# A change to a kernel

A Trainium2 kernel in raw Bass. Each change is traced through the code before it is run; then its result is given, and at the end why.

## The inputs

From the reference program:

~~~python
D_MODEL = 1024
BATCH = 1
SEQ = 256
DEPTH = 2
ATTN_HEAD_DIM = 64
ATTN_HEADS = D_MODEL // 256
ATTN_V_DIM = 2 * ATTN_HEAD_DIM
ATTN_QK_WIDTH = ATTN_HEADS * 2 * ATTN_HEAD_DIM
ATTN_V_WIDTH = ATTN_HEADS * ATTN_V_DIM
Q_BLOCK = 128
ROPE_THETA = 10000.0
SSM_GROUP_CH = 16
SSM_GROUPS = D_MODEL // 32
SSM_WIDTH = SSM_GROUPS * SSM_GROUP_CH
SSM_STATE = 64
SSM_DT_MIN = 1e-3
SSM_DT_MAX = 1e-1
N_BRANCHES = 2
OFF_K = ATTN_QK_WIDTH
OFF_V = OFF_K + ATTN_QK_WIDTH
OFF_U = OFF_V + ATTN_V_WIDTH
OFF_G = OFF_U + SSM_WIDTH
IN_WIDTH = OFF_G + N_BRANCHES * D_MODEL
D_FF = 256 * ((8 * D_MODEL // 3 + 255) // 256)
N_EXPERTS = 8
TOP_K = 2
MOE_BLOCK = 256
RMS_EPS = 1e-6
kernel_name = "hybrid_diffattn_s5_moe_encoder"
_drawn_inputs = setup_inputs
def setup_inputs(seed: int = 0) -> dict:
    key = jax.random.key(seed)
    ks = iter(jax.random.split(key, 40))
    f32 = jnp.float32
    n_dense = (DEPTH + 1) // 2
    n_moe = DEPTH // 2
    def nrm(shape, scale):
        return jax.random.normal(next(ks), shape, f32) * scale
    def gain(shape):
        return 1.0 + nrm(shape, 0.02)
    ssm_p = (DEPTH, 2, SSM_GROUPS, SSM_STATE)
    n_idx = jnp.arange(SSM_STATE, dtype=f32)
    return {
        "x": nrm((BATCH, SEQ, D_MODEL), 1.0),
        "norm_mix": gain((DEPTH, D_MODEL)),
        "w_in": nrm((DEPTH, D_MODEL, IN_WIDTH), D_MODEL ** -0.5),
        "attn_lambda": nrm((DEPTH, 4, ATTN_HEAD_DIM), 0.1),
        "attn_subln": gain((DEPTH, ATTN_V_DIM)),
        "ssm_lam_re": -0.5 + nrm(ssm_p, 0.01),
        "ssm_lam_im": math.pi * n_idx + nrm(ssm_p, 0.01),
        "ssm_log_dt": jax.random.uniform(next(ks), (DEPTH, 2, SSM_GROUPS), f32,
                                         math.log(SSM_DT_MIN), math.log(SSM_DT_MAX)),
        "ssm_b_re": nrm((DEPTH, 2, SSM_GROUPS, SSM_STATE, SSM_GROUP_CH), (2 * SSM_GROUP_CH) ** -0.5),
        "ssm_b_im": nrm((DEPTH, 2, SSM_GROUPS, SSM_STATE, SSM_GROUP_CH), (2 * SSM_GROUP_CH) ** -0.5),
        "ssm_c_re": nrm((DEPTH, 2, SSM_GROUPS, SSM_GROUP_CH, SSM_STATE), (2 * SSM_STATE) ** -0.5),
        "ssm_c_im": nrm((DEPTH, 2, SSM_GROUPS, SSM_GROUP_CH, SSM_STATE), (2 * SSM_STATE) ** -0.5),
        "ssm_d": nrm((DEPTH, SSM_WIDTH), 1.0),
        "w_glu": nrm((DEPTH, SSM_WIDTH, SSM_WIDTH), SSM_WIDTH ** -0.5),
        "w_branch": nrm((DEPTH, N_BRANCHES, ATTN_V_WIDTH, D_MODEL), ATTN_V_WIDTH ** -0.5),
        "w_out": nrm((DEPTH, D_MODEL, D_MODEL), D_MODEL ** -0.5),
        "norm_ffn": gain((DEPTH, D_MODEL)),
        "ffn_w1": nrm((n_dense, D_MODEL, D_FF), D_MODEL ** -0.5),
        "ffn_w3": nrm((n_dense, D_MODEL, D_FF), D_MODEL ** -0.5),
        "ffn_w2": nrm((n_dense, D_FF, D_MODEL), D_FF ** -0.5),
        "moe_router": nrm((n_moe, D_MODEL, N_EXPERTS), D_MODEL ** -0.5),
        "moe_w1": nrm((n_moe, N_EXPERTS, D_MODEL, D_FF), D_MODEL ** -0.5),
        "moe_w3": nrm((n_moe, N_EXPERTS, D_MODEL, D_FF), D_MODEL ** -0.5),
        "moe_w2": nrm((n_moe, N_EXPERTS, D_FF, D_MODEL), D_FF ** -0.5),
        "norm_final": gain((D_MODEL,)),
    }
def setup_inputs(seed=0):
    import zlib
    import numpy as np
    out = dict(_drawn_inputs(seed))
    spreads = {}
    factors = {}
    for name, (base, spread) in spreads.items():
        noise = np.random.default_rng([zlib.crc32(name.encode()), seed]).standard_normal(out[name].shape)
        drawn = base * np.exp(spread * noise) if base else spread * noise
        out[name] = __import__('jax').numpy.asarray(drawn.astype(out[name].dtype))
    for name, factor in factors.items():
        out[name] = (out[name] * factor).astype(out[name].dtype)
    return out
~~~

## The kernel

This version passes the check below. Parts that the changes do not touch are left out, as marked.

~~~python
import math
import concourse.bass as bass
from concourse import mybir
from contextlib import ExitStack
P = 128
SEQ, D = 256, 1024
TH = SEQ // P
KD = D // P
HEADS, HD = 4, 64
WA = HEADS * 2 * HD
NGATE = 2
IN_WIDTH = 4 * WA + NGATE * D
# ... lines 13 to 15 left out
PAIRS, GC, NS = 16, 16, 64
# ... lines 17 to 20 left out
FC = 256
NCH = D_FF // FC
MIX_TILES, FFN_TILES = 25, 3 * NCH
# ... lines 24 to 27 left out
C_ID, C_TRI, C_ONE, C_IOTA, C_SEL, C_COS, C_SIN = 0, 128, 256, 384, 512, 640, 768
C_ROW, C_SLOT, C_END = 896, 898, 899
GROUPS = (0, 2, 1, 3)
B_TURNS = (6, 7, 0, 1, 2, 3, 4, 5)
# ... lines 32 to 70 left out
class Order:
    def __init__(self, eng, sem):
        self.eng, self.sem, self.n, self.turn, self.per = eng, sem, 0, None, 0
    def step(self, ins):
        ins.then_inc(self.sem, 1)
        self.n += 1
        self.eng.wait_ge(self.sem, self.n if self.turn is None else self.turn * self.per + self.n)
    def loop(self, turn, per):
        self.turn, self.per, self.start = turn, per, self.n
    def end(self, trips=None):
# ... lines 81 to 84 left out
def build(nc, x, norm_mix, w_in, attn_lambda, attn_subln, ssm_lam_re, ssm_lam_im, ssm_log_dt, ssm_b_re, ssm_b_im,
# ... lines 86 to 89 left out
    MUL, ADD, SUB = ALU.mult, ALU.add, ALU.subtract
    ctx = ExitStack()
    with ctx:
        def sb(name, shape, dt=f32):
            return ctx.enter_context(nc.sbuf_tensor(name, shape, dt))
        def sem(name):
            return ctx.enter_context(nc.semaphore(name))
# ... lines 97 to 109 left out
        cst = sb("cst", [P, C_END])
        par = sb("par", [P, 7, 64])
        subln = sb("subln", [P, 2, P])
        small = sb("small", [P, 128])
        with nc.sbuf_tensor("php_last", [P, 256], f32) as php_last:
# ... lines 115 to 126 left out
        ident = cst[:, C_ID:C_ID + P]
# ... lines 128 to 131 left out
        def area(start, size):
            return ssm[:, start:start + size]
        bbt = area(0, 4096).rearrange("p (q d r s) -> p q d r s", q=PAIRS, d=2, r=2)
        cblk = area(4096, 4096).rearrange("p (r q i h) -> p r q i h", r=2, q=PAIRS, i=8)
        ut4 = area(8192, 1024).rearrange("p (q c) -> p q c", q=PAIRS)
        cbm = area(9216, 1024).rearrange("p (q c) -> p q c", q=PAIRS)
        w1t = area(10240, 1024).rearrange("p (r j c) -> p r j c", r=2, c=16)
        w16t = area(11264, 128).rearrange("p (r j c) -> p r j c", r=2, c=2)
        TMP, LOOP = 11520, 11392
# ... lines 141 to 150 left out
        braw, bbar = powers(area(0, 1024)), powers(area(TMP + 2048, 1024))
        bt = [powers(area(1024 + 1024 * i, 1024)) for i in range(2)]
        pt = [powers(area(c0, 1024)) for c0 in (14592, TMP)]
        craw = [area(c0, 1024).rearrange("p (i a s) -> p i a s", i=8, a=2) for c0 in (8192, TMP + 1024)]
# ... lines 155 to 157 left out
        kdiag = area(LOOP + 1792, 256).rearrange("p (q h) -> p q h", q=PAIRS)
# ... lines 159 to 166 left out
        def c_power(k):
            return whole(cblk[:, :, :, k:8 - k:7 - 2 * k, :])
        banks = [ctx.enter_context(nc.psum_tensor(f"bank{i}", [P, 512], f32)) for i in range(8)]
        PJ, PY, PV, TR = banks[0:2], banks[2:4], banks[4:6], banks[6:8]
        raw_full = [sem(f"raw_full{i}") for i in range(RAWS)]
        hi_ready, lo_ready, tile_used = sem("hi_ready"), sem("lo_ready"), sem("tile_used")
        loads, x_in = sem("loads"), sem("x_in")
# ... lines 174 to 180 stand in the diff
        tr_free = [sem("tr_free0"), sem("tr_free1")]
        at_hi_ready, at_lo_ready = sem("at_hi_ready"), sem("at_lo_ready")
# ... lines 183 to 185 left out
        act_par, dve_par = sem("act_par"), sem("dve_par")
        rot_ready = sem("rot_ready")
        v_ready = sem("v_ready")
        braw_full = sem("braw_full")
# ... lines 190 to 228 left out
        def moe_full_value(j, turn):
            s = moe_slot(j)
            base = raw_uses(s, T_MOE) if s < 3 else 0
            first = min(i for i in range(FFN_TILES) if moe_slot(i) == s)
# ... lines 233 to 238 left out
        def row(i, n=1):
            return gflat[0:64, i * P:(i + n) * P]
        lamv = gflat[:, 4 * P:8 * P].rearrange("p (l a b c) -> p l a b c", l=2, a=2, b=2)
        lamp = gflat[:, 26 * P:28 * P].rearrange("p (j c) -> p j c", c=HD)
        R_LR, R_LI, R_DT, R_EDT, R_lr, R_li, R_k, R_red, R_er, R_sn, R_sh, R_t, R_u, R_den, R_am = (
            0, 1, 2, 3, 8, 9, 10, 11, 12, 13, 14, 15, 23, 24, 25)
        PACK = 16
        A_RE, A_IM, CO_RE, CO_IM, COS, SIN, RAD4 = range(7)
# ... lines 247 to 270 left out
        def wait_read(eng, name):
            s, v = free_at[name]
            eng.wait_ge(s, v)
        def wait_turn(eng, name):
            eng.wait_ge(tr_full, TURN[name] + 1)
# ... lines 276 to 312 left out
        ht_rows_hi = ht_hi[:, :, :].rearrange("p f s -> p (f s)").rearrange("p (f s) -> p f s", s=P)
        ht_rows_lo = ht_lo[:, :, :].rearrange("p f s -> p (f s)").rearrange("p (f s) -> p f s", s=P)
# ... lines 315 to 321 stand in the diff
        row_tmp = small[:, 80:81]
        y_rows = u_flat
        Y_START = 16 * 3
        comb_banks = (TR[0], TR[1], PV[0], PV[1])
        def phase_product(tt, dst, m, r1, r16):
            return tt(dst.rearrange("p (j a c) -> p j a c", j=4, a=2),
                      w1t[:, r1, 4 * m:4 * m + 4, :].unsqueeze(2).broadcast_to([P, 4, 2, 16]),
                      w16t[:, r16, 4 * m:4 * m + 4, :].unsqueeze(3).broadcast_to([P, 4, 2, 16]), MUL)
# ... lines 330 to 332 left out
        def product(tt, own, dst, src, j0, re, im, temps, conj):
            def num(i, q0, q1):
                n = par[:, i, j0 + 2 * q0:j0 + 2 * q1].rearrange("p (q d) -> p q d", d=2)
                return n.unsqueeze(3).broadcast_to([P, q1 - q0, 2, GC])
            def source(r, q0, q1):
                return next(aps[r][:, q0 - a:q1 - a] for a, b, aps in src if a <= q0 and q1 <= b)
            t1, t2 = temps
            for q0, q1, _ in dst:
                for r in range(2):
                    tt(t1[:, r, q0:q1], source(r, q0, q1), num(re, q0, q1), MUL)
                for r in range(2):
                    last = tt(t2[:, r, q0:q1], source(1 - r, q0, q1), num(im, q0, q1), MUL)
            own.step(last)
            for q0, q1, aps in dst:
# ... lines 347 to 353 stand in the diff
            sq = [squares[:, 64 * i:64 * i + 64].rearrange("p (r j) -> p r j", r=2) for i in range(2)]
            def small_t(t, n):
                return t[:, 0:64 * n].rearrange("p (r j n) -> p r j n", r=2, j=32)
            def cmul(out_re, out_im, a, a_swapped, b_re, b_im, s1, s2):
                tt(s1, a, b_re, MUL)
                own.step(tt(s2, a_swapped, b_im, MUL))
                tt(out_re, s1[:, 0], s2[:, 0], SUB)
                own.step(tt(out_im, s1[:, 1], s2[:, 1], ADD))
            def square(dst, src):
# ... lines 363 to 381 stand in the diff
            if c == 0:
                return len(FIRST_TILES) - 1
# ... lines 384 to 392 left out
        def _(sp):
            sp.dma_start(cst[:, C_ID:C_ID + P], consts[:, C_ID:C_ID + P]).then_inc(ident_in, 16)
# ... lines 395 to 397 left out
            def load(slot, parts):
                for dst, src in parts:
                    sp.dma_start(dst, src).then_inc(raw_full[slot], 16)
            def split_k(slot, w, k0, c0, n):
                kk = TW // n
                dst = raw[:, slot, :].rearrange("p (k c) -> p k c", c=n)
                src = w[k0 * P:(k0 + kk) * P, c0:c0 + n].rearrange("(k p) c -> p k c", p=P)
# ... lines 405 to 432 left out
            def inner_moves(l):
                sp.wait_ge(kc_ready, 2 * (l + 1))
                for half in range(2):
                    for g in range(2):
                        for i in range(4):
                            r0, s0 = 64 * g + GC * i, 64 * g + 32 * half
                            sp.dma_start(cbm[r0:r0 + GC, 8 * half:8 * half + 8, :],
                                         kc[s0:s0 + GC, :, GC * (3 - i):GC * (3 - i) + 64]).then_inc(cbm_in, 16)
            def mixer(l):
                t = T_MIX[l]
                for n in (W_IN_COLUMN[name] for name in W_IN_ORDER[l]):
                    for kh in range(2):
                        static_tile(t, lambda s: split_k(s, w_in[l, :, :], 4 * kh, 512 * n, 512))
                        t += 1
                        if t == 2:
                            sp.dma_start(cst[:, C_TRI:C_END], consts[:, C_TRI:C_END]).then_inc(loads, 16)
# ... lines 449 to 467 left out
            with sp.Fori(0, NCH - 1) as c:
                for i, (kind, ahead) in enumerate((("a", 1), ("b", 1), ("c", 0))):
# ... lines 470 to 475 left out
                    else:
                        k0 = 0 if kind == "a" else 4
                        dst = raw[:, slot, :].rearrange("p (k w c) -> p k w c", w=2, c=FC)
                        for j, w in enumerate((f1, f3)):
                            src = w[k0 * P:(k0 + 4) * P, bass.ds(c * FC + FC, FC)].rearrange("(k p) c -> p k c", p=P)
                            sp.dma_start(dst[:, :, j, :], src).then_inc(raw_full[slot], 16)
# ... lines 482 to 514 left out
        def _(pe):
            def mm(o, a, b, start, stop):
                return pe.matmul(o, a, b, start=start, stop=stop)
# ... lines 518 to 526 left out
            def transposes(name, sources):
                bank = open_turn(name)
                for i, src in enumerate(sources):
                    rows = src.shape[0]
                    last = pe.transpose(bank[:, i * rows:(i + 1) * rows], src, ident[0:rows, 0:rows])
                last.then_inc(tr_full, 1)
            def proj(t, l, i, k0, first, last, between=None, rows=None):
                pe.wait_ge(lo_ready, t + 1)
                s = t % SPLITS
                for th in range(TH):
                    if rows is not None:
                        pe.wait_ge(at_lo_ready, at_count(l, rows[0], 2 * th + rows[1]))
                    if first and i == PJ_PER_LAYER - 1:
                        pe.wait_ge(x_added, 8 * l + th + 1)
                    elif first and i > 0:
                        pe.wait_ge(pj_free[th], pj_read(l, i - 1))
                    for k in range(4):
                        m = three(PJ[th][:, :], at_hi[:, k0 + k, th * P:(th + 1) * P], at_lo[:, k0 + k, th * P:(th + 1) * P],
                                  hi[:, s, k * 512:(k + 1) * 512], lo[:, s, k * 512:(k + 1) * 512],
                                  first and k == 0, last and k == 3)
                    if last and th == 0:
                        m.then_inc(pj0_full, 1)
                    if between is not None and th == 0:
                        between()
                m.then_inc(tile_used, 1)
# ... lines 552 to 561 left out
            def s5_in(l, m):
# ... lines 563 to 566 left out
                for e in range(2):
                    for d in range(2):
                        for r in range(2):
                            for g in range(2):
                                rows = slice(64 * g, 64 * g + 64)
# ... lines 572 to 574 left out
            def s5_out(l, m):
# ... lines 576 to 580 left out
                for e in range(2):
                    q = 2 * m + e
                    o = PY[q // 8][:, (q % 8) * 64:(q % 8) * 64 + 64]
                    for d in range(2):
                        for r in range(2):
                            for g in range(2):
                                rows = slice(64 * g, 64 * g + 64)
                                states = xs[rows, r, e, 0:64] if d == 0 else xs[rows, r, e, 66:130]
                                mm(o[rows, :], cblk[rows, r, q, 4 * d:4 * d + 4, :].rearrange("p i h -> p (i h)"), states,
                                   d + r == 0, False)
                    for g in range(2):
                        rows = slice(64 * g, 64 * g + 64)
                        last = mm(o[rows, :], cbm[rows, q, :], ut4[rows, q, :], False, True)
                last.then_inc(y_done, 1)
            def inner(l):
# ... lines 596 to 603 stand in the diff
                    for half in range(2):
                        for g in range(2):
# ... lines 606 to 612 stand in the diff
                            for r in range(2):
# ... lines 614 to 622 stand in the diff
                for th in range(TH):
                    for j in range(2):
                        i = 2 * j + th
                        for q4 in range(4):
                            o = PV[th][32 * q4:32 * q4 + 32, :].rearrange("p (k j c) -> p k j c", k=4, j=2)
                            m = mm(o[:, :, j, :], cst[:, C_SEL + 32 * i:C_SEL + 32 * i + 32],
# ... lines 629 to 642 stand in the diff
                if c == 0:
                    open_turn((l, "sc", j))
                else:
                    pe.wait_ge(half_scores, 8 * l + j + 1)
                mm(bank[:, c * SEQ:(c + 1) * SEQ], q_t[c * HD:(c + 1) * HD, h, th * P:(th + 1) * P],
# ... lines 648 to 654 left out
            def head_out(l, j):
                bank, h = TR[TURN[(l, "o", j)] % 2], j // 2
                pe.wait_ge(wt_ready, 8 * l + j + 1)
                for i in range(2):
                    m = mm(bank[:, 2 * P:3 * P], wdiff_t[:, i, :], vreg[:, i, h * P:(h + 1) * P], i == 0, i == 1)
                m.then_inc(tr_full, 1)
            def mixer(l):
                t = T_MIX[l]
                norm_t(l, "x", 0)
                proj(t, l, 0, 0, True, False, lambda: norm_t(l, "x", 1), rows=("x", 0))
                pe.wait_ge(at_lo_ready, at_count(l, "x", 3))
# ... lines 666 to 676 stand in the diff
                    bank = open_turn((l, "u", g))
                    for q in range(8):
                        for g2 in range(2):
                            for j in range(2):
                                r0, rows = 64 * g2 + 32 * j, slice(64 * j, 64 * j + 64)
                                m = mm(bank[r0:r0 + 32, 64 * q:64 * q + 64],
                                       u_rows[rows, 2 * (8 * g + q) + g2, :, :].rearrange("p t c -> p (t c)"),
                                       ident[rows, rows], True, True)
# ... lines 685 to 696 left out
                for g in B_TURNS:
                    bank = open_turn((l, "b", g))
                    for i in range(8):
                        q, d, r = 2 * g + i // 4, i // 2 % 2, i % 2
                        for g2 in range(2):
                            rows = slice(64 * g2, 64 * g2 + 64)
                            src = bpre[rows, r, q, 4 * d:4 * d + 4, :] if q < 12 else bpre_end[r][rows, q - 12, 4 * d:4 * d + 4, :]
# ... lines 704 to 710 left out
                wait_read(pe, (l, "b", B_TURNS[-2]))
                wait_read(pe, (l, "b", B_TURNS[-1]))
# ... lines 713 to 968 left out
        def _(act):
# ... lines 970 to 978 left out
            def split_static(t):
                s = raw_slot(t)
                split(t, raw_full[s], 32 * (raw_uses(s, t) + 1), raw[:, s, :], t % SPLITS, t >= SPLITS)
            def at_part(l, kind, g, k0, kn, c0, scale=1.0):
                bank = wait_turn(act, (l, kind, g))
                act.activation(at_hi[:, k0:k0 + kn, c0:c0 + P], bank[:, 0:kn * P].rearrange("p (k c) -> p k c", k=kn),
                               ACT.Copy, scale=scale).then_inc(at_hi_ready, 1)
            def squares(n, added=None):
# ... lines 987 to 993 left out
            def roots(stage):
                act.wait_ge(var_ready, stage + 1)
# ... lines 996 to 998 left out
            def load_gain(src):
                act.dma_start(a_flat, src.partition_broadcast(P)).then_inc(gain_in, 16)
            def evac(name, dst, bank_cols=512):
                bank = wait_turn(act, name)
                act.activation(dst, bank[:, 0:bank_cols], ACT.Copy).then_inc(tr_free[TURN[name] % 2], 1)
            def from_pj(l, i, tile, dst, func, scale=1.0, view=None):
                for th in range(TH):
# ... lines 1006 to 1009 left out
                    src = PJ[th][:, :] if view is None else view(PJ[th][:, :])
                    factor = scale(th) if callable(scale) else scale
                    act.activation(dst(th), src, func, scale=factor).then_inc(pj_free[th], 1)
# ... lines 1013 to 1018 left out
            def scale_second(l, j):
                act.wait_ge(factor_ready, 8 * l + j + 1)
                act.activation(second, TR[TURN[(l, "sc", j)] % 2][:, SEQ:2 * SEQ], ACT.Copy, scale=col(C1)).then_inc(second_scaled, 1)
            def weights_back(l, j):
                act.wait_ge(wt_tr, 8 * l + j + 1)
                act.activation(wdiff_t, TR[TURN[(l, "o", j)] % 2][:, 0:2 * P].rearrange("p (t q) -> p t q", t=2),
                               ACT.Copy).then_inc(wt_ready, 1)
# ... lines 1026 to 1037 left out
            def state_numbers(l):
                for g in range(4):
                    bank = wait_turn(act, (l, "ct", g))
                    r, d = g // 2, g % 2
                    for odd in range(2):
                        rows = slice(64 * odd, 64 * (odd + 1))
# ... lines 1044 to 1047 left out
            def inner_copies(l):
                act.wait_ge(rot_ready, 4 * l + 4)
                for b, bank in enumerate(PY):
                    act.wait_ge(kc_full, 2 * l + b + 1)
                    act.activation(kc[:, 4 * b:4 * b + 4, :], bank[:, 0:448].rearrange("p (q c) -> p q c", q=4),
                                   ACT.Copy).then_inc(kc_ready, 1)
            def scan_tables(l, m):
# ... lines 1055 to 1057 left out
                act.activation(decay[m % 2][:, :, 1:64],
                               par[:, RAD4, 32 * l + 4 * m:32 * l + 4 * m + 4].unsqueeze(2).broadcast_to([P, 4, 63]),
                               ACT.Copy).then_inc(decay_ready, 1)
# ... lines 1061 to 1069 left out
            def mixer(l):
# ... lines 1071 to 1075 left out
                else:
# ... lines 1077 to 1079 left out
                    squares(0)
                    act.wait_ge(dve_rows, 1)
                    act.activation(row(R_er), row(R_lr), ACT.Exp)
                    squares(1)
                    split_static(1)
                    act.dma_start(gflat[:, 4 * P:8 * P], attn_lambda.rearrange("l a c -> (l a c)").partition_broadcast(P)).then_inc(lam_in, 16)
# ... lines 1086 to 1101 stand in the diff
                from_pj(l, 1, t + 3, lambda th: vreg[:, th, :], ACT.Copy, inverse)
                for g in range(2):
                    evac((l, "u", g), ut4[:, 8 * g:8 * g + 8, :].rearrange("p q c -> p (q c)"))
# ... lines 1105 to 1112 left out
                for th in range(TH):
                    evac_heads(l, "k", th, k_t)
# ... lines 1115 to 1121 stand in the diff
                    act.activation(col(LEXP, 4), col(LSUM, 4), ACT.Exp).then_inc(lam_exp, 1)
                for s in range(8):
# ... lines 1124 to 1131 left out
                    if s == 7:
                        act.wait_ge(y_done, DUOS * (l + 1))
                        for half in range(2):
                            act.activation(s4[:, 512 * half:512 * half + 512], PY[half][:, :], ACT.Gelu).then_inc(gelu_ready, 1)
# ... lines 1136 to 1141 left out
                for th in range(TH):
                    act.wait_ge(chan_full, 2 * l + th + 1)
                    act.activation(at_hi[:, 4:8, th * P:(th + 1) * P], PV[th][:, :].rearrange("p (k s) -> p k s", k=4),
                                   ACT.Copy).then_inc(at_hi_ready, 1)
# ... lines 1146 to 1148 left out
                for th in range(TH):
                    act.wait_ge(at_lo_ready, at_count(l, "sa", th))
                    act.activation(s_t[:, :, th * P:(th + 1) * P], PV[th][:, :].rearrange("p (k s) -> p k s", k=4),
                                   ACT.Copy).then_inc(s_ready, 1)
# ... lines 1153 to 1181 left out
                if l == 1:
                    act.wait_ge(router_in, 16)
                    act.activation(router_parts[:, :, 0:NE], router, ACT.Copy).then_inc(router_hi_ready, 1)
# ... lines 1185 to 1194 left out
            act.dma_start(row(R_LR), ssm_lam_re.rearrange("l d (q g) s -> (l d q) (g s)", g=2)).then_inc(rows_in, 16)
            act.dma_start(row(R_LI), ssm_lam_im.rearrange("l d (q g) s -> (l d q) (g s)", g=2)).then_inc(rows_in, 16)
            act.dma_start(row(R_DT)[:, 0:2], ssm_log_dt.rearrange("l d (q g) -> (l d q) g", g=2)).then_inc(rows_in, 16)
            act.wait_ge(rows_in, 48)
            act.activation(row(R_EDT)[:, 0:2], row(R_DT)[:, 0:2], ACT.Exp).then_inc(act_par, 1)
# ... lines 1200 to 1205 left out
            def hidden_hi(n, cols):
                act.wait_ge(ht_tr, n)
                act.activation(ht_hi[:, :, 0:cols], TR[0][:, 0:2 * cols].rearrange("p (f s) -> p f s", f=2),
                               ACT.Copy).then_inc(ht_hi_ready, 1)
# ... lines 1210 to 1231 left out
            def gathered(n):
                for g in range(2):
                    act.wait_ge(xe_full, 2 * n + (g - 1))
                    act.activation(at_hi[:, 4 * g:4 * g + 4, 0:P], banks[4 + g][:, :].rearrange("p (k c) -> p k c", k=4),
                                   ACT.Copy).then_inc(xe_hi_ready, 1)
# ... lines 1237 to 1239 left out
            def hidden_hi_of(b, c):
                act.wait_ge(ht_tr, b * NEC + (NCH + c + 1))
                act.activation(ht_rows_hi[:, 0:h_width(c) // P, :], TR[0][:, 0:h_width(c)].rearrange("p (f s) -> p f s", s=P),
                               ACT.Copy).then_inc(ht_hi_ready, 1)
# ... lines 1244 to 1252 left out
            def expert_step(b, c, final=False):
# ... lines 1254 to 1256 left out
                if c == 2 and final:
                    act.wait_ge(pg_full, b + 1)
                    act.activation(gate_t, TR[1][:, 0:SEQ].rearrange("p (t c) -> p t c", t=TH), ACT.Copy)
                    act.activation(place_gate, TR[1][:, SEQ:SEQ + 1], ACT.Copy).then_inc(gt_ready, 1)
# ... lines 1261 to 1286 left out
            for n in range(2):
                act.wait_ge(tail_half, n + 1)
                act.activation(at_hi[:, 4 * n:4 * n + 4, P:2 * P], PY[n][:, :].rearrange("p (k c) -> p k c", k=4),
                               ACT.Copy, scale=place_gate).then_inc(tail_hi, 1)
            for n in range(2):
# ... lines 1292 to 1301 left out
                if n == 0:
                    own.step(m)
                    act.activation(col(VAR, 2), col(SS, 2), ACT.Copy, scale=1.0 / D, bias=EPS).then_inc(var_ready, 1)
            for th in range(TH):
                act.wait_ge(tail_gained, th + 1)
                act.wait_ge(tail_inv, th + 1)
                act.activation(xn[:, th, 0:512], xn[:, th, 0:512], ACT.Copy, scale=inverse(th)).then_inc(left_ready, 1)
        @block.vector
        def _(dve):
            own = Order(dve, dve_own)
            tt, ts, stt = dve.tensor_tensor, dve.tensor_scalar, dve.scalar_tensor_tensor
            def split(t, slot, src):
                dve.wait_ge(hi_ready, t + 1)
                tt(lo[:, slot, :], src, hi[:, slot, :].bitcast(f32), SUB).then_inc(lo_ready, 1)
            def split_moe(b, j):
                split(b * FFN_TILES + (T_MOE + j), (T_MOE + j) % SPLITS, raw[:, moe_slot(j), :])
            def split_static(t):
                split(t, t % SPLITS, raw[:, raw_slot(t), :])
            def at_part(l, kind, g, k0, kn, c0, scale=None):
                bank = TR[TURN[(l, kind, g)] % 2]
                dve.wait_ge(at_hi_ready, at_count(l, kind, g))
                src = bank[:, 0:kn * P].rearrange("p (k c) -> p k c", k=kn)
                dst, first = at_lo[:, k0:k0 + kn, c0:c0 + P], at_hi[:, k0:k0 + kn, c0:c0 + P].bitcast(f32)
                if scale is None:
                    tt(dst, src, first, SUB).then_inc(at_lo_ready, 1)
                else:
                    stt(dst, src, scale, first, MUL, SUB).then_inc(at_lo_ready, 1)
            def gained(stage, n, th):
                if stage == 0:
                    dve.wait_ge(gain_spread, n + 1)
                else:
                    dve.wait_ge(gain_in, 16 * (stage + 1))
# ... lines 1334 to 1343 stand in the diff
                ts(col(RH, 2), col(RI, 2), 0.5, None, MUL).then_inc(inv_ready, 1)
            def quarters(l, kind, n, scale=None):
                for th in range(TH):
                    at_part(l, kind, 2 * th + n, 4 * n, 4, th * P, scale)
            def rotary(l, name, dst):
                i = place_of(l, name)
                cos_t, sin_t = (cst[:, c:c + 128].rearrange("p (t c) -> p t c", t=2) for c in (C_COS, C_SIN))
                for th in range(TH):
# ... lines 1352 to 1355 left out
                    src = PJ[th][:, :]
# ... lines 1357 to 1388 left out
            def next_factor(k):
                def times(i):
                    return par[:, i:i + 1, 0:32].broadcast_to([P, 2, 32])
                src = par[:, CO_RE:CO_IM + 1, 0:32] if k == 0 else coef[:, k - 1]
# ... lines 1393 to 1412 left out
            def inner_diagonal(l):
# ... lines 1414 to 1416 left out
                for g in range(2):
                    rows = slice(64 * g, 64 * g + GC)
# ... lines 1419 to 1456 left out
            def mixer(l):
                t = T_MIX[l]
                if l > 0:
                    for th in range(TH):
                        add_ffn(0, th)
                    add_ffn(1, 0)
# ... lines 1463 to 1476 stand in the diff
                    input_power(b_power(1), 1)
                split_static(t + 4)
# ... lines 1479 to 1586 left out
            dve.wait_ge(rows_in, 48)
            dve.wait_ge(act_par, 1)
# ... lines 1589 to 1591 left out
            tt(halves(row(R_lr)), halves(row(R_LR)), dt, MUL).then_inc(dve_rows, 1)
# ... lines 1593 to 1596 left out
            own.step(tt(halves(row(R_li)), halves(row(R_LI)), dt, MUL))
            own.step(ts(row(R_k), row(R_li), 1.0 / (2 * math.pi), MAGIC, MUL, ADD))
            own.step(ts(row(R_k), row(R_k), -MAGIC, None, ADD))
            own.step(stt(row(R_red), row(R_k), -TWO_PI_A, row(R_li), MUL, ADD))
            own.step(stt(row(R_red), row(R_k), -TWO_PI_B, row(R_red), MUL, ADD))
            own.step(stt(row(R_red), row(R_k), -TWO_PI_C, row(R_red), MUL, ADD))
# ... lines 1603 to 1630 stand in the diff
            dve.wait_ge(loads, 16)
            bank = wait_turn(dve, "par")
            dve.tensor_copy(par[:, :, :].rearrange("p i (l q d) -> p (i l) q d", l=2, q=PAIRS),
                            bank[:, 0:448].rearrange("p (x d q) -> p x q d", d=2, q=PAIRS)).then_inc(tr_free[TURN["par"] % 2], 1)
            mixer(0)
            def hidden2(g, tr, first):
                for th in range(TH):
                    dve.wait_ge(g_ready, g + th)
                    if not first:
# ... lines 1640 to 1792 left out
            for th in range(TH):
                dve.wait_ge(tail_root, th + 1)
                dve.reciprocal(col(RI + th), col(RT + th)).then_inc(tail_inv, 1)
# ... lines 1796 to 1799 left out
        def _(pool):
            own = Order(pool, pool_own)
            tt = pool.tensor_tensor
            def load_matrices(l):
                for r, src in enumerate((ssm_b_re, ssm_b_im)):
# ... lines 1805 to 1815 stand in the diff
                                   ssm_d[l, :].rearrange("(q g c) -> g c q", g=2, c=GC)[g, :, :],
                                   allow_slow_non_contiguous=True).then_inc(dskip_in, 16)
# ... lines 1818 to 1838 left out
            def turn_forward(l, m):
# ... lines 1840 to 1850 left out
                for po, src, r in ((p1, z, 0), (p2, z[:, ::-1], 1)):
                    for d in range(2):
                        dst = po[:, :, :, 0, :] if d == 0 else po[:, :, :, 1, ::-1]
                        last = tt(dst, src[:, :, :, d, :], w[:, r:r + 1, :, d, :].broadcast_to([P, 2, 2, 64]), MUL)
# ... lines 1855 to 1857 left out
                    pool.wait_ge(y_done, n - 1)
                f1, f2 = (a.rearrange("p r (e c) -> p r e c", e=2) for a in (po1, po2))
# ... lines 1860 to 1867 stand in the diff
            for l in range(2):
# ... lines 1869 to 1878 stand in the diff
                        if k == 4:
                            mark(b_part)
                        product(tt, own, b_power(k), b_power(k - 1) if k > 1 else whole(bbar), 32, A_RE, A_IM, pt, False)
# ... lines 1882 to 1905 left out
            def after(i):
                tt(small[:, 82 + i:83 + i], ident[:, 0:1], ident[:, 0:1], MUL).then_inc(pool_passed, 1)
# ... lines 1908 to 1969 left out
~~~

## The check

Each version is built for the chip and then run in the instruction-level simulator with its race detector on. The run must end, and the outputs must be finite and agree with the reference within bounds. A version can fail by a data race, a semaphore race, a deadlock, NaN or inf, wrong values, a read of memory that it has not written, or a refusal by the build. The simulator fills memory that was never written with NaN and refuses most reads of bytes that still belong to an earlier tile.

## Change 1, to the kernel above

~~~diff
--- before.py
+++ after.py
@@ -174,7 +174,7 @@
         rows_in, lam_in = sem("rows_in"), sem("lam_in")
         router_hi_ready, router_ready = sem("router_hi_ready"), sem("router_ready")
         gain_in, row_zero, gain_spread, ident_in = sem("gain_in"), sem("row_zero"), sem("gain_spread"), sem("ident_in")
-        bc_in = sem("bc_in")
+        b_in = sem("b_in")
         dskip_in = sem("dskip_in")
         sq_ready, var_ready, root_ready, xn_ready = sem("sq_ready"), sem("var_ready"), sem("root_ready"), sem("xn_ready")
         tr_full = sem("tr_full")
@@ -315,7 +315,8 @@
         gate_t = gate_store[:, :].rearrange("p (t c) -> p t c", t=TH)
         dve_mark, power_mark = small[:, 20:21], small[:, 21:22]
         dve_rows, sel_early, inv_ready = sem("dve_rows"), sem("sel_early"), sem("inv_ready")
-        BC_LOADS = 16 * 12
+        B_LOADS, C_LOADS = 16 * 8, 16 * 4
+        den_ready, radius_ready, c_in = sem("den_ready"), sem("radius_ready"), [sem("c_in0"), sem("c_in1")]
         KC_LOADS = 16 * 16
         place_gate = small[:, 93:94]
         numbers = small[:, 74:80].rearrange("p (k t) -> p k t", t=TH)
@@ -347,7 +348,7 @@
                 tt(aps[0], t1[:, 0, q0:q1], t2[:, 0, q0:q1], ADD if conj else SUB)
                 last = tt(aps[1], t1[:, 1, q0:q1], t2[:, 1, q0:q1], SUB if conj else ADD)
             own.step(last)
-        def phasors(eng, own, l, temps, squares):
+        def phasors(eng, own, l, temps, squares, first, end):
             tt = eng.tensor_tensor
             j0 = 32 * l
             t1, t2 = temps
@@ -363,19 +364,21 @@
                 s1, s2 = (small_t(t, 1)[:, :, :, 0] for t in (t1, t2))
                 cmul(dst[:, 0, :], dst[:, 1, :], src, src[:, ::-1, :], src[:, 0:1, :].broadcast_to([P, 2, 32]),
                      src[:, 1:2, :].broadcast_to([P, 2, 32]), s1, s2)
-            square(sq[0], par[:, COS:SIN + 1, j0:j0 + 32])
-            own.step(eng.tensor_copy(w1t[:, :, :, 0], sq[0]))
-            square(sq[1], sq[0])
-            for power in range(1, 5):
+            if first == 1:
+                square(sq[0], par[:, COS:SIN + 1, j0:j0 + 32])
+                own.step(eng.tensor_copy(w1t[:, :, :, 0], sq[0]))
+                square(sq[1], sq[0])
+            for power in range(first, end):
                 p, k = sq[power % 2], 2 ** (power - 1)
                 a = w1t[:, :, :, 0:k]
                 cmul(w1t[:, 0, :, k:2 * k], w1t[:, 1, :, k:2 * k], a, a[:, ::-1, :, :],
                      p[:, 0:1, :].unsqueeze(3).broadcast_to([P, 2, 32, k]),
                      p[:, 1:2, :].unsqueeze(3).broadcast_to([P, 2, 32, k]), small_t(t1, k), small_t(t2, k))
                 square(sq[(power + 1) % 2], p)
-            eng.memset(w16t[:, 0, :, 0:1], 1.0)
-            eng.memset(w16t[:, 1, :, 0:1], 0.0)
-            own.step(eng.tensor_copy(w16t[:, :, :, 1], sq[1]))
+            if end == 5:
+                eng.memset(w16t[:, 0, :, 0:1], 1.0)
+                eng.memset(w16t[:, 1, :, 0:1], 0.0)
+                own.step(eng.tensor_copy(w16t[:, :, :, 1], sq[1]))
         def place_in_step(c, kind):
             return STEP_AT[c] + [k for k, _ in STEPS[c % NEC]].index(kind)
         def up_last(c):
@@ -596,8 +599,6 @@
                 if l == 0:
                     pe.wait_ge(loads, 16)
                 pe.wait_ge(b_part, l + 1)
-                for bank in PY:
-                    mm(bank[:, 0:448], ident, cst[:, C_TRI:C_TRI + 1].broadcast_to([P, 448]), True, False)
                 pe.wait_ge(kdiag_ready, l + 1)
                 pe.wait_ge(c_ready, l + 1)
                 for b, bank in enumerate(PY):
@@ -606,7 +607,8 @@
                             k = slice(64 * g, 64 * g + GC)
                             o = bank[64 * g + 32 * half:64 * g + 32 * half + GC, 0:448].rearrange("p (q c) -> p q c", q=4)
                             q0 = 8 * half + 4 * b
-                            mm(o[:, :, 3 * GC:4 * GC], ident[k, k], kdiag[k, q0:q0 + 4, :], False, False)
+                            pe.matmul(o[:, :, 3 * GC:4 * GC], ident[k, k], kdiag[k, q0:q0 + 4, :], start=True, stop=False,
+                                      skip_group_check=True)
                     for i in range(4):
                         for d in range(2):
                             c0 = 112 * i + (0 if d else 3 * GC)
@@ -614,9 +616,9 @@
                                 for half in range(2):
                                     for g in range(2):
                                         q, rows, r0 = 8 * half + 4 * b + i, slice(64 * g, 64 * g + 64), 64 * g + 32 * half
-                                        m = mm(bank[r0:r0 + GC, c0:c0 + 64], bbar[rows, r, q, d, :],
-                                               cblk[rows, r, q, 4 * d:4 * d + 4, :].rearrange("p i h -> p (i h)"),
-                                               False, i == 3 and d == 1 and r == 1)
+                                        m = pe.matmul(bank[r0:r0 + GC, c0:c0 + 64], bbar[rows, r, q, d, :],
+                                                      cblk[rows, r, q, 4 * d:4 * d + 4, :].rearrange("p i h -> p (i h)"),
+                                                      start=False, stop=i == 3 and d == 1 and r == 1, skip_group_check=True)
                     m.then_inc(kc_full, 1)
             def channels(l):
                 pe.wait_ge(gelu_ready, 2 * l + 2)
@@ -629,14 +631,9 @@
                                    s4.rearrange("p (k q c) -> p k q c", k=4, q=4)[:, :, q4, :], True, True)
                     m.then_inc(chan_full, 1)
             def states_numbers_t(l):
-                pe.wait_ge(bc_in, BC_LOADS * (l + 1))
+                pe.wait_ge(c_in[l], C_LOADS)
                 for g in range(4):
                     transposes((l, "ct", g), [craw[g // 2][:, 4 * (g % 2) + i, :, :].rearrange("p a s -> p (a s)") for i in range(4)])
-            def raw_matrices():
-                pe.wait_ge(bc_in, BC_LOADS)
-                for r in range(2):
-                    m = mm(PY[r][:, :], ident, braw[:, r].rearrange("p q d h -> p (q d h)"), True, True)
-                m.then_inc(braw_full, 1)
             def scores(l, j, c):
                 h, th = j // 2, j % 2
                 bank = TR[TURN[(l, "sc", j)] % 2]
@@ -666,11 +663,11 @@
                 proj(t + 1, l, 0, 4, False, True)
                 if l == 0:
                     pe.wait_ge(dve_par, 1)
+                    pe.wait_ge(radius_ready, 1)
                     transposes("par", [row(PACK + i) for i in range(7)])
+                proj(t + 2, l, 1, 0, True, False)
                 if l == 0:
-                    raw_matrices()
                     states_numbers_t(0)
-                proj(t + 2, l, 1, 0, True, False)
                 proj(t + 3, l, 1, 4, False, True)
                 pe.wait_ge(pj_free[1], pj_read(l, 0))
                 for g in range(2):
@@ -1086,16 +1083,24 @@
                     act.dma_start(subln[:, :, :].rearrange("p l c -> p (l c)"),
                                   attn_subln.rearrange("l c -> (l c)").partition_broadcast(P)).then_inc(lam_in, 16)
                     act.wait_ge(dve_rows, 2)
-                    act.activation(row(R_sn), row(R_red), ACT.Sin)
+                    act.activation(row(PACK + SIN), row(R_red), ACT.Sin)
                     act.activation(row(R_sh), row(R_red), ACT.Sin, scale=0.5).then_inc(act_par, 1)
                 quarters(l, "x", 1)
                 split_static(t + 2)
+                if l == 0:
+                    for r, src in enumerate((ssm_c_re, ssm_c_im)):
+                        for a in range(2):
+                            act.dma_start(craw[r][:, :, a, :], src[l, :, :, :, :].rearrange("d g h s -> (d g h) s")
+                                          .rearrange("(i p) s -> p i s", p=P)).then_inc(c_in[l], 16)
                 roots(2 * l)
                 split_static(t + 3)
                 act.wait_ge(inv_ready, 2 * l + 1)
                 from_pj(l, 0, t + 1, lambda th: u_rows[:, :, th, :], ACT.Copy, inverse,
                         view=lambda b: b.rearrange("p (g c) -> p g c", g=2 * PAIRS))
                 if l == 0:
+                    act.wait_ge(b_in, B_LOADS)
+                    for r in range(2):
+                        act.activation(PY[r][:, :], braw[:, r].rearrange("p q d h -> p (q d h)"), ACT.Copy).then_inc(braw_full, 1)
                     state_numbers(0)
                 split_static(t + 4)
                 split_static(t + 5)
@@ -1115,7 +1120,7 @@
                 bflat = area(0, 4096)
                 for g in B_TURNS:
                     evac((l, "b", g), bflat[:, g * 512:(g + 1) * 512])
-                    if g == 1:
+                    if g == (B_TURNS[-1] if l == 0 else 1):
                         scan_tables(l, 0)
                 if l == 0:
                     act.wait_ge(lam_ready, 1)
@@ -1334,10 +1339,14 @@
                 half = slice(n * 512, (n + 1) * 512)
                 tt(xn[:, th, half], xres[:, th, half], PV[n][:, :] if stage == 0 else gain[:, half], MUL).then_inc(xn_ready, 1)
             def inverses(stage):
+                variances(stage)
+                inverse_roots(stage)
+            def variances(stage):
                 dve.wait_ge(sq_ready, stage + 1)
                 tt(col(SS, 2), col(SS, 2), col(SS2, 2), ADD).then_inc(sum_ready, 1)
                 dve.wait_ge(sum_ready, stage + 1)
                 ts(col(VAR, 2), col(SS, 2), 1.0 / D, EPS, MUL, ADD).then_inc(var_ready, 1)
+            def inverse_roots(stage):
                 dve.wait_ge(root_ready, stage + 1)
                 dve.reciprocal(col(RI, 2), col(RT, 2)).then_inc(whole_inv, 1)
                 dve.wait_ge(whole_inv, stage + 1)
@@ -1463,14 +1472,16 @@
                     quarters(l, "x", 0)
                     add_ffn(1, 1)
                     quarters(l, "x", 1)
-                split_static(t + 2)
-                inverses(2 * l)
-                if l == 0:
+                if l > 0:
+                    split_static(t + 2)
+                    inverses(2 * l)
+                    split_static(t + 3)
+                else:
+                    wait_read(dve, "par")
                     for k in range(4):
                         next_factor(k)
-                    dve.wait_ge(braw_full, 1)
+                    dve.wait_ge(braw_full, 2)
                     input_power(whole(bbar), 0)
-                split_static(t + 3)
                 if l == 0:
                     wait_read(dve, (0, "ct", 2))
                     wait_read(dve, (0, "ct", 3))
@@ -1603,28 +1614,27 @@
             ts(row(R_red), row(R_red), 3.1415925, -3.1415925, ALU.min, ALU.max).then_inc(dve_rows, 1)
             split_static(1)
             quarters(0, "x", 1)
+            variances(0)
             dve.wait_ge(act_par, 2)
-            a_re, a_im, co_re, co_im, cos, sin, rad4 = (row(PACK + i) for i in range(7))
+            a_re, a_im, co_re, co_im, cos, sin = (row(PACK + i) for i in range(6))
+            dve.wait_ge(den_ready, 1)
             own.step(tt(row(R_t), row(R_sh), row(R_sh), MUL))
+            own.step(dve.reciprocal(row(R_den), row(R_den)))
             own.step(ts(cos, row(R_t), -2.0, 1.0, MUL, ADD))
-            own.step(dve.tensor_copy(sin, row(R_sn)))
-            own.step(tt(a_re, row(R_er), cos, MUL))
+            tt(a_re, row(R_er), cos, MUL)
             own.step(tt(a_im, row(R_er), sin, MUL))
-            own.step(tt(rad4, row(R_er), row(R_er), MUL))
-            own.step(tt(rad4, rad4, rad4, MUL))
-            own.step(tt(row(R_t), row(R_LR), row(R_LR), MUL))
-            own.step(tt(row(R_u), row(R_LI), row(R_LI), MUL))
-            own.step(tt(row(R_t), row(R_t), row(R_u), ADD))
-            own.step(dve.reciprocal(row(R_den), row(R_t)))
             own.step(ts(row(R_am), a_re, -1.0, None, ADD))
-            own.step(tt(row(R_t), row(R_am), row(R_LR), MUL))
+            tt(row(R_t), row(R_am), row(R_LR), MUL)
             own.step(tt(row(R_u), a_im, row(R_LI), MUL))
             own.step(tt(row(R_t), row(R_t), row(R_u), ADD))
             own.step(tt(co_re, row(R_t), row(R_den), MUL))
-            own.step(tt(row(R_t), a_im, row(R_LR), MUL))
+            tt(row(R_t), a_im, row(R_LR), MUL)
             own.step(tt(row(R_u), row(R_am), row(R_LI), MUL))
             own.step(tt(row(R_t), row(R_t), row(R_u), SUB))
             tt(co_im, row(R_t), row(R_den), MUL).then_inc(dve_par, 1)
+            split_static(2)
+            inverse_roots(0)
+            split_static(3)
             dve.wait_ge(lam_in, 32)
             own.step(tt(lamp.rearrange("p (l a) c -> p l a c", l=2), lamv[:, :, :, 0, :], lamv[:, :, :, 1, :], MUL))
             dve.tensor_reduce(col(LSUM, 4), lamp, AX.X, ADD).then_inc(lam_ready, 1)
@@ -1805,11 +1815,12 @@
                     for d in range(2):
                         v = src[l, d, :, :, :].rearrange("(q g) s h -> g s q h", g=2)
                         for g in range(2):
-                            pool.dma_start(braw[64 * g:64 * (g + 1), r, :, d, :], v[g, :, :, :]).then_inc(bc_in, 16)
+                            pool.dma_start(braw[64 * g:64 * (g + 1), r, :, d, :], v[g, :, :, :]).then_inc(b_in, 16)
+            def load_states(l):
                 for r, src in enumerate((ssm_c_re, ssm_c_im)):
                     for a in range(2):
                         pool.dma_start(craw[r][:, :, a, :], src[l, :, :, :, :].rearrange("d g h s -> (d g h) s")
-                                       .rearrange("(i p) s -> p i s", p=P)).then_inc(bc_in, 16)
+                                       .rearrange("(i p) s -> p i s", p=P)).then_inc(c_in[l], 16)
             def load_dskip(l):
                 for g in range(2):
                     pool.dma_start(dskip[64 * g:64 * g + GC, l, :],
@@ -1860,8 +1871,16 @@
                 tt(xs[:, 0, :, 1:129], f1[:, 0], f2[:, 0], SUB)
                 tt(xs[:, 1, :, 1:129], f1[:, 1], f2[:, 1], ADD).then_inc(states_ready, 1)
             pool.memset(gain[0:32, :], 0.0).then_inc(row_zero, 1)
+            pool.wait_ge(rows_in, 48)
+            tt(row(R_t), row(R_LR), row(R_LR), MUL)
+            own.step(tt(row(R_u), row(R_LI), row(R_LI), MUL))
+            tt(row(R_den), row(R_t), row(R_u), ADD).then_inc(den_ready, 1)
             pool.wait_ge(raw_full[1], 32)
             load_matrices(0)
+            pool.wait_ge(act_par, 2)
+            radius = row(PACK + RAD4)
+            own.step(tt(radius, row(R_er), row(R_er), MUL))
+            tt(radius, radius, radius, MUL).then_inc(radius_ready, 1)
             load_dskip(0)
             load_dskip(1)
             wait_read(pool, "par")
@@ -1869,10 +1888,12 @@
                 if l == 1:
                     pool.wait_ge(y_done, DUOS)
                     load_matrices(1)
+                    load_states(1)
                     pool.wait_ge(at_lo_ready, at_count(0, "m", 3))
-                    pool.wait_ge(bc_in, BC_LOADS * 2)
+                    pool.wait_ge(b_in, B_LOADS * 2)
+                phasors(pool, own, l, (area(14592, 512), area(15104, 512)), php_last, 1, 3)
                 c_chain(l)
-                phasors(pool, own, l, (area(14592, 512), area(15104, 512)), php_last)
+                phasors(pool, own, l, (area(14592, 512), area(15104, 512)), php_last, 3, 5)
                 if l == 1:
                     product(tt, own, whole(bbar), whole(braw), 32, CO_RE, CO_IM, pt, False)
                     for k in range(1, 5):
~~~

### Trace

1. Hunks in order.
 - `bc_in` becomes `b_in`; `BC_LOADS` (192) splits into `B_LOADS` 128 and `C_LOADS` 64; new `den_ready`, `radius_ready`, `c_in[0..1]`.
 - `phasors` takes `first, end`, and is called as (1,3) and (3,5) around `c_chain`.
 - `inner` loses the PY zeroing matmuls; the kdiag matmul has start=True on 16 rows and 64 columns.
 - `states_numbers_t` waits on `c_in[l]`; `raw_matrices` goes from PE.
 - The PE mixer adds `radius_ready` and moves `proj(t + 2)`.
 - ACT writes sin directly, issues the layer 0 C loads, and copies braw to PY.
 - `scan_tables(0,0)` moves behind the last B turn.
 - DVE splits `inverses` and reorders layer 0; Pool computes R_den and RAD4.
 - Pool splits `load_states`.

2. B counts. `load_matrices` has 2 sources × 2 d × 2 g = 8 DMAs, so 128 = `B_LOADS`. The C loops have 2×2 = 4 DMAs, so 64 = `C_LOADS`. Layer 0 comes from ACT and layer 1 from Pool, each on its own semaphore. Pool waits `b_in` 256 at layer 1, and layer 1's loads follow the layer 0 full count through `y_done`. ACT waits 128 before its braw copy. PE waits `c_in[l]` 64 before transposes. These counts agree.

3. The semaphore `b_in` in layer 0: is every wait on a total? ACT waits 128, while layer 1 loads can only start after `y_done` reaches DUOS, far later than ACT's wait. That closes.

4. `phasors` split. Old range(1,5): powers 1,2,3,4. The calls (1,3) do 1,2 and (3,5) do 3,4. The initial block runs at first==1 and the w16t block at end==5. Power 1 uses sq[1] and writes sq[0]; power 2 uses sq[0] and writes sq[1]; power 3 uses sq[1], writes sq[0]; power 4 uses sq[0], writes sq[1]. The last `tensor_copy(w16t, sq[1])` matches. Does `c_chain` spoil state between calls? `squares` is `php_last`, w1t is area 10240..11264. The temps 14592 and 15104 are overwritten by `c_chain` perhaps, but they carry nothing between powers. `c_chain`'s body is left out. It uses `product`, whose temps `pt` are 14592.. and TMP 11520..12544; neither overlaps w1t nor w16t (11264..11392). Each `cmul` ends in a step, so the temps' reuse on Pool is ordered.

5. The first phasors call now precedes `c_chain`: are its writes free and its input ready? It reads `par[:, COS:SIN+1]`, and Pool has `wait_read(pool, "par")` before the loop. It writes area 14592..15616 and w1t 10240..11264. In layer 0, `craw` occupies 8192..9216 and TMP+1024 = 12544..13568; braw is 0..1024; bbar 13568..14592; `pt[0]` 14592..15616. Disjoint. At layer 1, w1t must be done with in layer 0: `wait_ge(y_done, DUOS)` follows all 8 duos, so phase products consumed it. Area 14592.. in layer 1 is likewise behind this wait and the "m" wait. The moved call sits behind these two waits as before.

6. DVE `next_factor` in layer 0 writes `coef`, and it and `input_power` use temporaries left out; their order behind `wait_read(dve, "par")` is explicit. DVE evacuates "par" itself with `tr_free`, so the wait covers its completion. The par product for coefficients now waits directly.

7. PY as holder of braw. ACT writes PY[0], PY[1], each [P,512], from braw [P,16,2,16] = 512 columns, two increments, and DVE waits 2. Is PY busy with another reader or writer? `gained` with stage 0 reads `PV[n]` for products, and gain spread is in PV. PE formerly wrote PY here after "par", so earlier users of PY are not displayed before it. ACT now writes after `inv_ready` 1 and `from_pj`, later than the PE write. The next PE write to PY is in `inner`, behind `b_part`, `kdiag_ready` and `c_ready`. Does the DVE read of PY finish before that? In layer 1 Pool writes bbar anew before `mark(b_part)`, so Pool must have waited on DVE's bbar; in layer 0 DVE itself increments `b_part` after its `input_power` calls, and that orders the PY reads before `inner`. ACT fp32 write of PSUM is legal. ACT's copy of 4-D source braw[:, r] flattened (q,d,h) is contiguous only if the layout is as the old matmul operand used, which it was.

8. `inner` accumulation. Formerly start=True zeroed columns 0..447 on all partitions through a product with `C_TRI:C_TRI+1`, a column broadcast. Now each (half, g) start=True matmul has output rows 64g+32half to +16, that is one quadrant each: 0, 64, 32, 96. The Trainium skill's PSUM page states that a first_mm clears bits over the whole bank in the quadrants written. So the four starts per bank clear four different quadrants, once each. The start writes strided columns `[:, :, 48:64]` for q=0..3, and sets bits only there.

9. The main matmuls write c0 = 112i+48 (d=0) to 112i+112, or 112i (d=1) to 112i+64. For i=0, d=0: columns 48..112. Columns 48..64 have bits set and accumulate; 64..112 are clear and overwrite. r=1 then accumulates. d=1: 0..48 overwrite, 48..64 accumulate. All 112 columns are written; i=3 ends at 448. Within a matmul mixed bits act per column, which the page states. Row 16..31 of each quadrant are not written now.

10. Who reads those unwritten rows? `inner_copies` copies `bank[:, 0:448]` on all 128 partitions, including rows 16..31, 48..63, 80..95, 112..127. Are they never-written memory? In layer 0 ACT's copy wrote PY[r][:, :] on all 128 partitions and 512 columns with braw, so the bytes are finite. In layer 1, PY held the FFN sums of `down2`, which for th = 0 cover 128 partitions × 512 columns of both banks. Finite too. Do these rows get used from kc? `inner_moves` reads `kc[s0:s0+GC]` with s0 = 64g+32half, 16 rows only. The garbage stays unused.

11. Bits in inactive rows: set per quadrant by the 16-row matmuls. Later `s5_out` begins each o with start at d+r==0, flags unchanged. That start clears the bank's bits in its quadrants; the columns of other q have finished accumulating or start fresh. Unchanged code.

12. Quadrant order within one kdiag operand: k = 64g..64g+16 rows, output 64g+32half; row tile from 64g, column tile 32. Row tiles 0 and 64 into different quadrants. Fine; the main matmuls have the same geometry. `skip_group_check=True` is a builder argument, needed since the first start covers only some columns; no printed line shows it used before. The old code interleaved groups under one covering start. Its acceptance is not settled by the printed lines.

13. R rows. ACT writes sin into row(PACK+SIN) = 16+5 = 21, and R_den = 24, R_t = 13+... from the tuple: R_t=15, R_u=23, R_am=25. PACK 16..22 and R_u 23 do not overlap. RAD4 = row 22. Pool computes R_t, R_u, R_den from LR, LI after `rows_in` 48. DVE writes R_t after `den_ready`, which fires after the add that reads R_t and R_u. DVE's R_u writes come after that as well. Pool's first step lets the add run after both products: the wait is on the second, R_u. R_t is an earlier Pool instruction on the same 64 partitions, each core serving its own share in order. Closed.

14. `dve.reciprocal(R_den, R_den)` runs after den_ready. Unstepped pairs: `tt(a_re, ...)` then stepped `a_im`, then `R_am` reads a_re; completion of a later instruction on the FIFO covers it. a_re reads cos after its step. `a_im` reads sin after `act_par` 2, which increments on R_sh, issued after Sin on FIFO ACT. R_er: ACT Exp also earlier. Pool's radius waits `act_par` 2, reads R_er, writes row 22. `radius_ready` and `dve_par` gate the transposes of rows 16..22. co_im increments `dve_par` after all.

15. Could the rows clash with lamv/lamp? lamp is gflat 26P..28P and lamv rows 4..7; lamp writes start at row 26. No overlap with 25.

16. Deadlock walk. PE: proj(t+1), waits lo_ready 2; "par" waits dve_par and radius_ready. Radius waits Pool's load_matrices issue and act_par 2; DVE split_static(1), quarters precede. Then proj(t+2) waits lo_ready 3, which DVE `split_static(2)` supplies after dve_par. `inverse_roots(0)` needs root_ready, from ACT `roots(0)`, which needs var_ready from `variances(0)`, issued earlier. ACT: split_static(2) needs the raw tile only, and hi slot release by tile_used of earlier tiles when t ≥ SPLITS. `split_static(3)` on DVE follows. proj(t+2) first, i=1, waits pj_free from `from_pj(0,0)`, which needs inv_ready 1, supplied by `inverse_roots`. Then DVE loads lam, waits `loads` 16 and "par" turn. PE's "par" was issued before proj(t+2), so no cycle. ACT state_numbers(0) waits "ct" turns: PE issues them after proj(t+2), which needs only splits 2 and pj_free, both ahead of state_numbers on ACT. ct turns need tr_free of par, by DVE, after `lam_in`. Then proj(t+3) needs split 3, done on both. ACT split 4 follows. No cycle.

17. craw load by ACT in layer 0: craw areas 8192.. and 12544..13568; any earlier user in layer 0? ssm's early aliases are left out, but Pool's former load wrote the same bytes earlier, after `raw_full[1]` 32. ACT's issue is later. ut4 (8192..9216) shares craw[0]: evac of "u" to ut4 comes after state_numbers, hence after the ct transposes read craw. Closed.

18. `scan_tables(0,0)` moved behind B_TURNS[-1] = 5, still called once in each layer; in layer 0 its decay consumers wait on `decay_ready`. The PE b turns do not need scan tables by a printed line, so a later issue delays only.

19. The riskiest new access is `inner`'s partial start, closed by quadrant-wise clearing and by 16-row reads in `inner_moves`. Rows 16..31 of PY are closed by ACT's full-bank copy. No fault is met on the printed lines; left-out temporaries of `next_factor` and `c_chain` leave some doubt. The forecast is a pass.

Verdict before the run: it passes the check (chance of passing: 77 in 100).

### Result

The version passed the check. It also gave the right result on a Trainium2 chip.

## Why change 1 passed

A near version failed with a data race:

~~~text
RaceCondition: Single-core race (core 0)
READ(par) without proper synchronization with prior op WRITE(par) which is DVE instruction #41, but this READ is only synchronized with DVE instructions through #39.
Prior Instruction I-7373 : DVE TensorCopy wait:S[tr_full]>=5 out=[dt.float32@par_set:[[448, 128], [1, 448]]] in=[dt.float32@bank6_set:[[512, 128], [32, 14], [1, 16], [16, 2]]]  update:S[tr_free0]++1
Current Instruction I-7374 : DVE TensorTensor out=[dt.float32@raw_set+8192:[[22528, 128], [1, 64]]] in=[dt.float32@par_set+128:[[448, 128], [64, 2], [1, 32]], dt.float32@par_set:[[448, 128], [0, 2], [1, 32]]] op=AluOpType.mult 
~~~

From that version to this one:

~~~diff
--- before.py
+++ after.py
@@ -317,5 +317,5 @@
         dve_rows, sel_early, inv_ready = sem("dve_rows"), sem("sel_early"), sem("inv_ready")
         B_LOADS, C_LOADS = 16 * 8, 16 * 4
-        den_ready, radius_ready, c_in = sem("den_ready"), sem("radius_ready"), sem("c_in")
+        den_ready, radius_ready, c_in = sem("den_ready"), sem("radius_ready"), [sem("c_in0"), sem("c_in1")]
         KC_LOADS = 16 * 16
         place_gate = small[:, 93:94]
@@ -632,5 +632,5 @@
                     m.then_inc(chan_full, 1)
             def states_numbers_t(l):
-                pe.wait_ge(c_in, C_LOADS * (l + 1))
+                pe.wait_ge(c_in[l], C_LOADS)
                 for g in range(4):
                     transposes((l, "ct", g), [craw[g // 2][:, 4 * (g % 2) + i, :, :].rearrange("p a s -> p (a s)") for i in range(4)])
@@ -1092,5 +1092,5 @@
                         for a in range(2):
                             act.dma_start(craw[r][:, :, a, :], src[l, :, :, :, :].rearrange("d g h s -> (d g h) s")
-                                          .rearrange("(i p) s -> p i s", p=P)).then_inc(c_in, 16)
+                                          .rearrange("(i p) s -> p i s", p=P)).then_inc(c_in[l], 16)
                 roots(2 * l)
                 split_static(t + 3)
@@ -1478,4 +1478,5 @@
                     split_static(t + 3)
                 else:
+                    wait_read(dve, "par")
                     for k in range(4):
                         next_factor(k)
@@ -1820,5 +1821,5 @@
                     for a in range(2):
                         pool.dma_start(craw[r][:, :, a, :], src[l, :, :, :, :].rearrange("d g h s -> (d g h) s")
-                                       .rearrange("(i p) s -> p i s", p=P)).then_inc(c_in, 16)
+                                       .rearrange("(i p) s -> p i s", p=P)).then_inc(c_in[l], 16)
             def load_dskip(l):
                 for g in range(2):
~~~

The place most easily broken is DVE's first read of `par` in layer 0. `tensor_copy(par[...])` increments `tr_free[TURN["par"] % 2]` just before `mixer(0)`. DVE's `wait_read(dve, "par")` stands before `next_factor(k)`, the first reader.

In the kernel before change 1, `inverses(2 * l)` stood between the two. Its `tt(...).then_inc(sum_ready, 1)` and `dve.wait_ge(sum_ready, stage + 1)` made DVE wait on one of its own instructions later than the copy. The change moves `variances(0)` and `inverse_roots(0)` ahead of the copy, so that shelter goes and the new wait replaces it.

The near version lacks that line. Its message names the DVE TensorCopy #41 writing `par` with `tr_free0` ++1, and a DVE TensorTensor reading `par_set+128` (128/64 = 2, `CO_RE`) and `par_set` at 0 (`A_RE`), which is `next_factor(0)`. The read was synchronized only through #39.

The deciding rule is that program order on VectorE does not make a same-engine read-after-write safe. The Trainium skill's VectorE page states it, and the message enforces it. This version also ran correctly on the chip; the near version on a chip: not run.

The trace in hindsight. Step 6 decided it: `wait_read(dve, "par")` covers DVE's own evacuation, though the trace did not list the waits lost with `inverses(2 * l)`. Step 19 named `inner`'s partial start as the riskiest; the message points to `par`.

Step 16: "Then DVE loads lam" is wrong. DVE waits `lam_in` 32; ACT issues those DMAs. The no-cycle finding stands.

Step 5: "Disjoint" is wrong for `pt[0]`, since `area(14592, 512)` and `area(15104, 512)` together are `pt[0]`'s 14592..15616. On the printed lines both are Pool's temporaries, and `cmul` and `product` each end in `own.step`, so the shared bytes are ordered. Its list of writes also leaves out the squares in `php_last`.

Step 12: "the same geometry" holds for the output rows and the first operand row only. The `kdiag` matmul contracts over 16 rows and the main matmuls over 64.

Step 4 on `c_chain`, step 7's "Pool must have waited on DVE's bbar" and step 12 on the builder rest on left-out lines or a guess. The result settles that the build accepts `skip_group_check=True` and that the simulator found no fault in the partial starts; the chip's right result was also observed.

To carry over. When a VectorE block with its own semaphore waits moves ahead of a write, check whether the next VectorE reader of that write still has a wait on the write or on a later VectorE instruction.
